# Forward pass through gated delta rule, sparse attention and state space layers

A Trainium2 kernel in raw Bass, and a series of changes to it. Each change is traced through the code, then its result is given.

The kernel keeps activations transposed in `hT` and `uT`, and the Sync engine streams weight slots through the four-deep `ring`. The Tensor engine multiplies them into PSUM banks, the Scalar engine evicts and applies functions, the Vector engine does norms, residual adds and elementwise work, and GpSimd prepares pooled values and distance biases. The attention part runs over 64 entries of `UNITS` as a software pipeline: `scores`, `shift`, exponential, `weigh`, `turn`, copy into `probT`, `values` and `finish`. Every order between engines is a hand-written semaphore count, and large buffers such as `bigA`, `bigB` and `small` are reused by later stages under different views. The state space part follows, with its tables built mostly on the Vector engine and moved through transposes, DMAs and matmuls.

## The inputs

The reference program's inputs, by name, type and shape:

~~~text
x: float32 [1, 512, 1024]
norm_mix: float32 [1, 1024]
w_in: float32 [1, 1024, 2568]
conv_w: float32 [1, 4, 1536]
w_pool: float32 [1, 4, 128, 128]
pool_scale: float32 [1, 512]
a_log: float32 [1, 4]
dt_bias: float32 [1, 4]
gdn_norm: float32 [1, 128]
w_out: float32 [1, 1024, 1024]
norm_mlp: float32 [1, 1024]
w_up: float32 [1, 1024, 4096]
w_down: float32 [1, 4096, 1024]
norm_final: float32 [1024]
l0_norm_2: float32 [1024]
l0_w_in_2: float32 [1024, 3632]
l0_cmp_k_pe_2: float32 [32, 64]
l0_cmp_k_w1_2: float32 [2048, 256]
l0_cmp_k_w2_2: float32 [256, 64]
l0_cmp_v_pe_2: float32 [32, 64]
l0_cmp_v_w1_2: float32 [2048, 256]
l0_cmp_v_w2_2: float32 [256, 64]
l0_w_out_2: float32 [1024, 1024]
l1_norm_2: float32 [1024]
l1_w_in_2: float32 [1024, 2048]
l1_log_dt_2: float32 [64]
l1_lambda_re_2: float32 [64, 64]
l1_lambda_im_2: float32 [64, 64]
l1_b_re_2: float32 [64, 64, 16]
l1_b_im_2: float32 [64, 64, 16]
l1_c_re_2: float32 [64, 16, 64]
l1_c_im_2: float32 [64, 16, 64]
l1_d_2: float32 [64, 16]
l1_w_glu_2: float32 [1024, 2048]
l1_w_out_2: float32 [1024, 1024]
l2_norm_2: float32 [1024]
l2_w_in_2: float32 [1024, 3632]
l2_cmp_k_pe_2: float32 [32, 64]
l2_cmp_k_w1_2: float32 [2048, 256]
l2_cmp_k_w2_2: float32 [256, 64]
l2_cmp_v_pe_2: float32 [32, 64]
l2_cmp_v_w1_2: float32 [2048, 256]
l2_cmp_v_w2_2: float32 [256, 64]
l2_w_out_2: float32 [1024, 1024]
l3_norm_2: float32 [1024]
l3_w_in_2: float32 [1024, 2048]
l3_log_dt_2: float32 [64]
l3_lambda_re_2: float32 [64, 64]
l3_lambda_im_2: float32 [64, 64]
l3_b_re_2: float32 [64, 64, 16]
l3_b_im_2: float32 [64, 64, 16]
l3_c_re_2: float32 [64, 16, 64]
l3_c_im_2: float32 [64, 16, 64]
l3_d_2: float32 [64, 16]
l3_w_glu_2: float32 [1024, 2048]
l3_w_out_2: float32 [1024, 1024]
final_norm_2: float32 [1024]
~~~

## The kernel

This version passes the check below. Parts that the changes do not touch are left out, as marked.

~~~python
import numpy as np
import concourse.bass as bass
from concourse import mybir
from contextlib import ExitStack
STOP = 99
D = 1024
T = 512
KT = D // 128
TT = T // 128
EPS = 1e-6
NEG = -1e30
NHG = 4
CH = 64
NCH = T // CH
FT = 4 * D // 128
PAD = 16
PW = T + PAD
CONV = 4
NH = 16
NG = 4
DH = 64
CMPB, CMPS = 32, 16
NCMP = (T - CMPB) // CMPS + 1
SG = 64
SC = 16
SP = 64
FR = 8
NC8 = T // FR
NPAIR = SG // 2
SLOTS = dict(inp=20, out=8, up=32, down=32, nsa=16, val=4, zed=8, nout=8, sin=16, glu=16, sout=8)
TILES = dict(inp=20, out=8, up=32, down=8, nsa=16, val=4, zed=8, nout=8, sin=16, glu=16, sout=8)
def bases(counts):
    at, out = 0, {}
    for name, n in counts.items():
        out[name] = at
        at += n
    return out, at
# ... lines 38 to 40 left out
TWO_PI = [6.28125, _mid, 2 * np.pi - 6.28125 - _mid]
PI32 = float(np.nextafter(np.float32(np.pi), np.float32(0)))
ROUND = 1.5 * 2.0 ** 23
CONST_W = dict(ident=128, ones=128, cumsum=128, block=128, half=256, maskneg=128, neg16=128,
               low32=128, low64=128, dist=512, cdist=TT * NCMP, cmask=TT * NCMP, slope=NH,
               invcount=4 * PAD)
CONST_AT, NCONST = bases(CONST_W)
PARAM_W = dict(norm_mix=8, norm_mlp=8, norm_final=8, l0_norm=8, l1_norm=8, final_norm=8,
               conv=12 * CONV, pool_scale=4, gdn_norm=1, a_log=16, dt_bias=16, kpe=CMPB, vpe=CMPB,
               d_skip=8, log_dt=NPAIR, lre=NPAIR, lim=NPAIR)
PARAM_AT, NPARAM = bases(PARAM_W)
def build(nc, A, out_dram):
    f32 = mybir.dt.float32
    ALU = mybir.AluOpType
    ACT = mybir.ActivationFunctionType
    AX = mybir.AxisListType
    i32 = mybir.dt.int32
    ctx = ExitStack()
    with ctx:
        def sb(name, shape):
            return ctx.enter_context(nc.sbuf_tensor(name, shape, f32))
        def sem(name):
            return ctx.enter_context(nc.semaphore(name))
# ... lines 64 to 66 left out
        RING = 4
# ... lines 68 to 74 left out
        ps = ctx.enter_context(nc.psum_tensor("ps", [128, 8, 512], f32))
        def const(name):
            a = CONST_AT[name]
            return consts[:, a:a + CONST_W[name]]
        def param(name):
            a = PARAM_AT[name]
            return params[:, a:a + PARAM_W[name]]
        def view(t, at, *dims):
            n = int(np.prod(dims))
            v = t[:, at:at + n]
            if len(dims) == 2:
                return v.rearrange("p (a b) -> p a b", b=dims[1])
            if len(dims) == 3:
                return v.rearrange("p (a b c) -> p a b c", b=dims[1], c=dims[2])
            return v
# ... lines 90 to 94 left out
        GA = TT * NHG * 128
# ... lines 96 to 106 left out
        nalog = small[:, 256:272]
        egl = small[:, 272:304]
        Sst = view(mixT[:, :, :].rearrange("p a b -> p (a b)"), 4 * T, 2, 512)
        vnew = mixT[:, 6, :]
        l2n = mixT[:, 4:6, :]
        sqb = urr
        gdnO = view(uflat, 0, NHG, T)
        w_pool = view(bigB, 0, 4, 128)
        ptmp = [bigB[:, 1024:1024 + PW], bigB[:, 2048:2048 + PW]]
        pooled = view(bigB, 4096, 4, T)
        eps_ap, one_ap = small[:, 304:305], small[:, 305:306]
        nsT = view(bigA, 0, 16, T)
        zsT = view(bigA, 8192, KT, T)
# ... lines 120 to 122 left out
        vcmp = bigA[0:NCMP, 16384:16384 + NG * DH]
        w1 = [bigB[:, 0:8192], bigB[:, 8192:16384]]
        w2 = [mixT[:, 6, 0:128], mixT[:, 6, 128:256]]
        w_gate = mixT[:, 7, 0:384]
        hid = [view(mixT[:, 5, :], 256 * i, 2, 2, 2 * NCMP) for i in range(2)]
        gate = small[:, 308:500].rearrange("p (t b h) -> p t b h", b=3, h=NH)
        pcT = bigB[0:NCMP, 0:NH * T].rearrange("p (h q) -> p h q", q=T)
        pc = [view(bigB, 13312 + i * 496, NH, NCMP) for i in range(TT)]
        dsl = view(bigB, 8192, 2, 512)
        prob = view(bigB, 9216, 2, 2, 512)
        probT = view(bigB, 11264, 2, 2, 512)
        cm, cs_ = small[:, 500:516], small[:, 516:532]
        amax = small[:, 532:536].rearrange("p (u b) -> p u b", b=2)
        anmax = small[:, 536:540].rearrange("p (u b) -> p u b", b=2)
        asum = small[:, 540:544].rearrange("p (u b) -> p u b", b=2)
        UNITS = [(t, half, qt) for t in range(KT) for half in range(2) for qt in range(TT)]
        suP = view(bigA, 0, KT, T)
        szT = view(bigA, 4096, KT, T)
        uc = view(bigA, 8192, SG, NC8)
        wri = [view(bigA, 12288 + 2048 * i, NPAIR, NC8) for i in range(2)]
        yF = view(bigA, 12288, KT, T)
        ptab = [view(bigA, 12288 + 288 * i, 9, NPAIR) for i in range(4)]
        pk = [bigA[:, 13440 + 32 * i:13472 + 32 * i] for i in range(16)]
        BWT = [view(bigB, 4096 * i, NPAIR, 128) for i in range(2)]
        Tm = view(bigB, 0, SG // 2, 128)
        Kl = bigB[0:SC, 4096:8192].rearrange("p (g c) -> p g c", c=128)
        Eri = [view(bigB, 8192 + 2048 * i, NPAIR, NC8) for i in range(2)]
        tmpS = [bigB[:, 12288 + 1024 * i:13312 + 1024 * i] for i in range(2)]
        rho = view(bigB, 12288, NPAIR, NC8)
        rot = [bigB[:, 2048 * i:2048 * i + 2048] for i in range(2)]
        bc = [view(bigB, 14336 + 512 * i, NPAIR, SC) for i in range(4)]
        CA = [view(uflat, 0, NPAIR, 128), view(mixT[:, :, :].rearrange("p a b -> p (a b)"), 0, NPAIR, 128)]
        prev = [view(bigA, 13984 + 256 * i, NPAIR, FR) for i in range(2)]
        mag = view(bigA, 14496, 9, NPAIR)
        mag8 = small[:, 308:340]
        rK = [small[:, 340 + 32 * i:372 + 32 * i] for i in range(6)]
        baS = [mixT[:, 2 * i:2 * i + 2, :].rearrange("p a b -> p (a b)") for i in range(2)]
        sg = view(bigB, 0, 2, T)
        gprod = view(bigB, 1024, 2, T)
        s_w1 = [sem("cmp_w1k_loaded"), sem("cmp_w1v_loaded")]
# ... lines 163 to 212 left out
        block = ctx.enter_context(nc.Block())
        ROUNDS = ["attn", "attnT", "ktok", "vtok", "gram", "AT", "A2", "A2T", "R2", "A4", "A4T", "R4",
                  "A8", "R8", "X32", "Y32", "R32", "X64", "Y64", "R64", "val", "kcT"]
        def hd(x, tt, h):
            return x[:, tt, h * 128:(h + 1) * 128]
        @block.sync
        def _(sp):
            for j in range(RING):
                sp.dma_start(ring[:, j, :], A["wstream"][j]).then_inc(slot_loaded[j], 16)
            with sp.Fori(1, {1: 20, 2: 20, 3: 20, 4: 92, 5: 128}.get(STOP, NSLOT) // RING) as m:
                for j in range(RING):
                    sp.wait_ge(slot_used, m * RING + j - RING + 1)
                    sp.dma_start(ring[:, j, :], A["wstream"][m * RING + j]).then_inc(slot_loaded[j], 16)
            if STOP < 99:
                for q in (s_wab, s_wpool, s_param, s_const):
                    sp.wait_ge(q, 16)
        @block.tensor
        def _(pe):
            def rms_pe(n):
                for k in range(KT):
                    pe.wait_ge(rms_sq, n * KT + k + 1)
                    i = pe.matmul(ps[:, 4, :], ones, uT[:, k, :], start=k == 0, stop=k == KT - 1)
                i.then_inc(rms_sum, 1)
            def tile_group(name, m, first=False, rhs=None):
                rhs = uT if rhs is None else rhs
                for j in range(4):
                    pe.wait_ge(slot_loaded[j], (m + SLOT0[name] // 4 + 1) * 16)
                    if not first:
                        pe.wait_ge(tile_evicted, m * 4 + TILE0[name] + j - 3)
                    for k in range(KT):
                        i = pe.matmul(ps[:, j, :], ring[:, j, k * 128:(k + 1) * 128], rhs[:, k, :],
                                      start=k == 0, stop=k == KT - 1)
                    i.then_inc(slot_used, 1)
            def linear(name, peeled=False, rhs=None):
                lo = 0
                if peeled:
                    tile_group(name, 0, first=True, rhs=rhs)
                    lo = 1
                with pe.Fori(lo, TILES[name] // 4) as m:
                    tile_group(name, m, rhs=rhs)
            pe.wait_ge(s_const, 16)
            rms_pe(0)
            pe.wait_ge(rms_out, KT)
            linear("inp", peeled=True)
            if STOP <= 1:
                return
            pe.wait_ge(s_wab, 16)
            for tt in range(TT):
                for k in range(KT):
                    i = pe.matmul(ps[:, 5, tt * 8:(tt + 1) * 8], uT[:, k, tt * 128:(tt + 1) * 128],
                                  w_ab[:, k * 8:(k + 1) * 8], start=k == 0, stop=k == KT - 1)
            i.then_inc(ab_ready, 1)
            pe.wait_ge(s_wpool, 16)
            for g in range(4):
                pe.wait_ge(pooled_done, g + 1)
                pe.wait_ge(tile_evicted, TILES["inp"])
                pe.matmul(ps[:, g, :], w_pool[:, g, :], pooled[:, g, :], start=True, stop=True).then_inc(pool_mm, 1)
            for i in range(8):
# ... lines 271 to 273 left out
                if i >= 2:
                    pe.wait_ge(l2_std, i - 1)
                pe.matmul(ps[:, 4 + i % 2, :], ones, uT[:, i, :], start=True, stop=True).then_inc(l2_sum, 1)
            pe.wait_ge(gate_b, 2)
            pe.wait_ge(pool_out, 4)
# ... lines 279 to 294 left out
            def qk(i, tt, h):
                return qkvT[:, i * 4 + h, tt * 128:(tt + 1) * 128]
# ... lines 297 to 336 left out
            if STOP <= 3:
                return
            pe.wait_ge(rnd_ev, 4 * len(ROUNDS))
            pe.wait_ge(qd_done, TT)
            for c in range(NCH):
                tt, half = c // 2, c % 2
                P = slice(64 * half, 64 * half + 64)
                S = Sst[:, c % 2, :]
# ... lines 345 to 406 left out
            for x in range(2):
# ... lines 408 to 411 left out
                for ht in range(2):
                    for l in range(CMPB):
                        for half in range(2):
                            P = slice(64 * half, 64 * half + 64)
# ... lines 416 to 435 left out
            for tt in range(TT):
                if tt >= 2:
                    pe.wait_ge(cs_x, tt - 1)
                for t in range(KT):
                    for half in range(2):
                        P = slice(64 * half, 64 * half + 64)
# ... lines 442 to 444 left out
            for tt in range(TT):
                pe.wait_ge(cs_p, tt + 1)
                for b in range(4):
# ... lines 448 to 450 left out
                    for h in range(4):
                        i = pe.transpose(ps[0:NCMP, 4 + n % 2, h * 128:(h + 1) * 128], pc[tt][:, b * 4 + h, :], ident)
                    i.then_inc(cs_t, 1)
            pe.wait_ge(cs_ev, 16)
            def scores(u):
                t, half, qt = UNITS[u]
                P = slice(64 * half, 64 * half + 64)
                W = (qt + 1) * 128
                if u >= 2:
                    pe.wait_ge(at_s, u - 1)
                for b in range(2):
                    i = pe.matmul(ps[:, u % 2 * 2 + b, 0:W], nsT[P, t, qt * 128:(qt + 1) * 128],
                                  nsT[P, 12 + 2 * b + t // 4, 0:W], start=True, stop=True)
                i.then_inc(at_qk, 1)
            def turn(u):
                t, half, qt = UNITS[u]
                pe.wait_ge(at_p, u + 1)
                if u >= 1:
                    pe.wait_ge(at_ev, u)
                for b in range(2):
                    for kt in range(qt + 1):
                        i = pe.transpose(ps[:, 4 + b, kt * 128:(kt + 1) * 128], prob[:, u % 2, b, kt * 128:(kt + 1) * 128], ident)
                i.then_inc(at_t, 1)
            def values(u):
                t, half, qt = UNITS[u]
                pe.wait_ge(at_ev, u + 1)
                if t >= 2 and half == 0 and qt == 0:
                    pe.wait_ge(at_o, t - 1)
                o = ps[64 * half:64 * half + 64, 6 + t % 2, qt * 128:(qt + 1) * 128]
                g = t // 4 * 2 + half
                for b in range(2):
                    for kt in range(qt + 1):
                        pe.matmul(o, vtok[:, kt, b * 256 + g * DH:b * 256 + (g + 1) * DH],
                                  probT[:, u % 2, b, kt * 128:(kt + 1) * 128], start=b == 0 and kt == 0, stop=False)
                pe.matmul(o, vcmp[:, g * DH:(g + 1) * DH], pcT[:, half * 8 + t, qt * 128:(qt + 1) * 128],
                          start=False, stop=True).then_inc(at_v, 1)
            for n in range(len(UNITS) + 2):
                if n < len(UNITS):
                    scores(n)
                if 1 <= n <= len(UNITS):
                    turn(n - 1)
                if n >= 2:
                    values(n - 2)
            pe.wait_ge(at_o, KT)
            linear("nout", rhs=mixT)
            if STOP <= 5:
                return
            rms_pe(4)
            pe.wait_ge(rms_out, 5 * KT)
            linear("sin")
            for c in range(4):
                pe.wait_ge(ba_done, c + 1)
                for ri in range(2):
                    for q in range(2):
                        if c or ri:
                            pe.wait_ge(bt_ev, c * 4 + ri * 2 + q - 1)
                        for g in range(4):
                            i = pe.transpose(ps[:, 4 + q, g * 128:(g + 1) * 128],
                                             baS[ri][:, (q * 4 + g) * 128:(q * 4 + g + 1) * 128], ident)
                        i.then_inc(bt_mm, 1)
            pe.wait_ge(uc_in, 64 * 16)
# ... lines 512 to 522 left out
            for part in range(2):
# ... lines 524 to 526 left out
                for n in range(4):
# ... lines 528 to 530 left out
                    for q in range(4):
                        for half in range(2):
                            pair = m * 4 + q
                            P = slice(64 * half, 64 * half + 64)
# ... lines 535 to 544 left out
                for n in range(2):
# ... lines 546 to 548 left out
                    for q in range(8):
                        for half in range(2):
                            pair = m * 8 + q
                            g = 2 * pair + half
                            P = slice(64 * half, 64 * half + 64)
# ... lines 554 to 558 left out
                            i = pe.matmul(o, CA[1][P, pair, :], wri[1][P, pair, 0:NC8 - 1], start=False, stop=True)
                    i.then_inc(y_mm, 1)
            pe.wait_ge(y_g, KT)
            linear("glu")
# ... lines 563 to 566 left out
        def _(act):
            count = [0]
            def own(i):
                count[0] += 1
                i.then_inc(acc_, 1)
                act.wait_ge(acc_, count[0])
            act.dma_start(hT[:, :, :], A["x"]).then_inc(s_x, 16)
            act.dma_start(consts[:, :], A["consts"]).then_inc(s_const, 16)
            act.dma_start(params[:, :], A["params"]).then_inc(s_param, 16)
            act.dma_start(w_ab, A["w_ab"]).then_inc(s_wab, 16)
            act.dma_start(bigB[:, 0:512], A["w_pool"]).then_inc(s_wpool, 16)
            def rms_act(n):
                for k in range(KT):
                    act.activation(uT[:, k, :], hT[:, k, :], ACT.Square).then_inc(rms_sq, 1)
                act.wait_ge(rms_sum, n + 1)
                act.activation(rms[:, :], ps[:, 4, :], ACT.Sqrt, scale=1.0 / D, bias=eps_ap).then_inc(rms_std, 1)
            act.wait_ge(s_x, 16)
            act.wait_ge(pads0, 3)
            rms_act(0)
            def evict(name, lo, hi, f):
                with act.Fori(lo // 4, hi // 4) as m:
                    for j in range(4):
                        act.wait_ge(slot_used, m * 4 + SLOT0[name] + j + 1)
                        f(m * 4 + j, ps[:, j, :]).then_inc(tile_evicted, 1)
# ... lines 591 to 597 left out
            for g in range(4):
                act.wait_ge(pool_mm, g + 1)
                act.activation(mixT[:, g, :], ps[:, g, :], ACT.Copy, scale=param("pool_scale")[:, g:g + 1]).then_inc(pool_out, 1)
            act.wait_ge(conv_silu, 8)
            act.wait_ge(ab_ready, 1)
            act.wait_ge(conv_silu, 12)
            for i in range(8):
                act.activation(uT[:, i, :], qkvT[:, i, :], ACT.Square).then_inc(l2_sq, 1)
            for i in range(8):
                act.wait_ge(l2_sum, i + 1)
                if i >= 2:
                    act.wait_ge(l2_out, i - 1)
                act.activation(l2n[:, i % 2, :], ps[:, 4 + i % 2, :], ACT.Sqrt, bias=eps_ap).then_inc(l2_std, 1)
            act.wait_ge(gate_b, 1)
            own(act.activation(ge, ga, ACT.Exp, scale=-1.0))
            act.activation(gl, ge, ACT.Ln, bias=one_ap).then_inc(gate_a, 1)
            act.activation(nalog, param("a_log"), ACT.Exp).then_inc(gate_a, 1)
            act.activation(bta.rearrange("p (t h) -> p t h", h=4), abS[:, :, 4:8], ACT.Sigmoid).then_inc(gate_a, 1)
            act.wait_ge(gate_b, 4)
            act.activation(eg, ps[:, 0, 0:16], ACT.Exp).then_inc(gate_a, 1)
            act.activation(egl, ps[:, 0, 32:64], ACT.Exp).then_inc(gate_a, 1)
            act.activation(ekd, gl, ACT.Exp).then_inc(gate_a, 1)
            for tt in range(TT):
                act.wait_ge(row_dec, tt + 1)
# ... lines 622 to 624 left out
            for tt in range(TT):
                act.wait_ge(row_mm, tt + 1)
                act.activation(A4T[:, tt, :], ps[:, 4 + tt, :], ACT.Exp).then_inc(row_exp, 1)
            if STOP <= 3:
                return
            for c in range(NCH):
                act.wait_ge(sc_o, c + 1)
                src = ps[:, 5 + 2 * (c % 2), 0:NHG * CH].rearrange("p (h c) -> p h c", c=CH)
                act.activation(gdnO[:, :, c * CH:(c + 1) * CH], src, ACT.Copy).then_inc(sc_oe, 1)
            act.wait_ge(sc_oe, NCH)
            sq = urr[1].rearrange("p a b -> p (a b)")
            for h in range(NHG):
                act.activation(sq[:, h * T:(h + 1) * T], gdnO[:, h, :], ACT.Square).then_inc(go_sq, 1)
            for h in range(NHG):
                act.wait_ge(go_sum, h + 1)
                act.activation(qkvT[:, h, :], ps[:, h, :], ACT.Sqrt, scale=1.0 / 128, bias=eps_ap).then_inc(go_std, 1)
            act.wait_ge(tile_evicted, TILE0["out"] + 8)
            rms_act(1)
# ... lines 643 to 656 left out
            for tt in range(TT):
                if tt < TT - 1:
                    act.wait_ge(v_done, tt + 1)
                else:
                    act.wait_ge(slot_used, SLOT0["val"] + 4)
                act.activation(vtok[:, tt, :], ps[:, tt, :], ACT.Copy).then_inc(tile_evicted, 1)
            act.wait_ge(g_mm, 1)
            act.activation(small[:, 308:500], ps[:, 5, 0:192], ACT.Sigmoid).then_inc(g_out, 1)
            evict("zed", 0, 8, lambda n, p: act.activation(zsT[:, n, :], p, ACT.Silu))
            for x in range(2):
# ... lines 667 to 671 left out
            for tt in range(TT):
                act.wait_ge(cs_x, tt + 1)
                f = pc[tt].rearrange("p h n -> p (h n)")
                act.wait_ge(cs_sub, tt + 1)
                act.activation(f, f, ACT.Exp).then_inc(cs_exp, 1)
            for n in range(16):
                act.wait_ge(cs_t, n + 1)
                tt, b = n // 4, n % 4
                act.activation(pcT[:, b * 4:b * 4 + 4, tt * 128:(tt + 1) * 128],
                               ps[0:NCMP, 4 + n % 2, :].rearrange("p (h q) -> p h q", q=128), ACT.Copy).then_inc(cs_ev, 1)
            for n in range(len(UNITS) + 1):
                if n < len(UNITS):
                    t, half, qt = UNITS[n]
                    W = (qt + 1) * 128
                    act.wait_ge(at_m, n + 1)
                    for b in range(2):
                        i = act.activation(prob[:, n % 2, b, 0:W], prob[:, n % 2, b, 0:W], ACT.Exp,
                                           bias=anmax[:, n % 2, b:b + 1], accum_out=asum[:, n % 2, b:b + 1])
                    i.then_inc(at_e, 1)
                if n >= 1:
                    u = n - 1
                    W = (UNITS[u][2] + 1) * 128
                    act.wait_ge(at_t, u + 1)
                    if u >= 2:
                        act.wait_ge(at_v, u - 1)
                    act.activation(probT[:, u % 2, :, 0:W], ps[:, 4:6, 0:W], ACT.Copy).then_inc(at_ev, 1)
            if STOP <= 5:
                return
            act.wait_ge(tile_evicted, TILE0["nout"] + 8)
            for x, name in enumerate(("ssm_b_re", "ssm_b_im", "ssm_c_re", "ssm_c_im")):
                act.dma_start(bc[x].rearrange("p g c -> p (g c)"), A[name]).then_inc(s_bc, 16)
            rms_act(4)
            act.activation(pk[0], param("log_dt"), ACT.Exp).then_inc(ssm_a, 1)
            act.wait_ge(ssm_b, 1)
            for k in range(9):
                i = act.activation(mag[:, k, :], pk[1], ACT.Exp, scale=float(k))
            i.then_inc(ssm_a, 1)
            act.activation(pk[6], pk[5], ACT.Sin).then_inc(ssm_a, 1)
            act.activation(pk[7], pk[5], ACT.Sin, scale=0.5).then_inc(ssm_a, 1)
            evict("sin", 0, 8, lambda n, p: act.activation(
                suP[:, n, :].rearrange("p (j c) -> p c j", c=NC8), p.rearrange("p (c j) -> p c j", j=FR), ACT.Copy))
            act.wait_ge(tile_evicted, TILE0["sin"] + 8)
            ucg = uc.rearrange("p (t g) c -> p t g c", g=8)
# ... lines 715 to 718 left out
            for c in range(4):
                for ri in range(2):
                    for q in range(2):
                        act.wait_ge(bt_mm, c * 4 + ri * 2 + q + 1)
                        act.activation(BWT[ri].rearrange("p g c -> p (g c)")[:, (c * 8 + q * 4) * 128:(c * 8 + q * 4 + 4) * 128],
                                       ps[:, 4 + q, :], ACT.Copy).then_inc(bt_ev, 1)
            act.wait_ge(ca_done, 4)
            for n in range(8):
                ri, q = n // 4, n % 4
                act.wait_ge(w_mm, n + 1)
                act.activation(wri[ri].rearrange("p g c -> p (g c)")[:, q * 512:(q + 1) * 512], ps[:, 4 + n % 2, :], ACT.Copy).then_inc(w_ev, 1)
            act.wait_ge(rot_in, 1)
            for part in range(2):
                for n in range(4):
# ... lines 733 to 736 left out
                    act.activation(Kl[:, n * 8:n * 8 + 8, :].rearrange("p (q h) c -> p h q c", h=2),
                                   ps[0:SC, m % 2 * 2:m % 2 * 2 + 2, :].rearrange("p h (q c) -> p h q c", c=128),
                                   ACT.Copy).then_inc(k_ev, 1)
                act.wait_ge(k_ev, (part + 1) * 4)
                act.wait_ge(t_zero, part + 1)
                for j in range(FR):
                    act.dma_start(Tm[16 * j:16 * j + 16, :, 16 * j:128], Kl[:, :, 0:128 - 16 * j]).then_inc(t_in, 16)
                for n in range(2):
                    m = part * 2 + n
                    act.wait_ge(y_mm, m + 1)
                    act.activation(uc[:, m * 16:m * 16 + 16, :].rearrange("p (q h) c -> p h q c", h=2),
                                   ps[:, 4 + n * 2:6 + n * 2, :].rearrange("p h (q c) -> p h q c", c=NC8),
                                   ACT.Copy).then_inc(y_ev, 1)
            act.wait_ge(y_ev, 4)
            for g in range(8):
                for j in range(FR):
                    act.dma_start(yF[16 * g:16 * g + 16, :, j * NC8:(j + 1) * NC8], ucg[16 * j:16 * j + 16, :, g, :]).then_inc(y_in, 16)
            for k in range(KT):
                act.wait_ge(y_d, k + 1)
                act.activation(uT[:, k, :], uT[:, k, :], ACT.Gelu_apprx_tanh).then_inc(y_g, 1)
            with act.Fori(0, 4) as m:
                for x in range(2):
# ... lines 759 to 767 left out
        def _(pool):
            count = [0]
            def own(i):
                count[0] += 1
                i.then_inc(plc, 1)
                pool.wait_ge(plc, count[0])
            pool.memset(projT[:, :, 0:PAD], 0.0).then_inc(pads0, 1)
            pool.memset(small[:, 304:305], EPS).then_inc(pads0, 1)
            pool.memset(small[:, 305:306], 1.0).then_inc(pads0, 1)
            if STOP <= 1:
                return
            pool.wait_ge(pads0, 3)
            pool.wait_ge(s_const, 16)
            for g in range(4):
                pool.wait_ge(tile_evicted, g + 1)
                w, src = 1, projT[:, g, :]
                for d in range(g + 1):
                    dst = ptmp[d % 2]
                    own(pool.tensor_tensor(dst[:, 2 * w - 1:PW], src[:, 2 * w - 1:PW], src[:, w - 1:PW - w], ALU.add))
                    src, w = dst, 2 * w
                mean = ptmp[(g + 1) % 2]
                own(pool.tensor_scalar(mean[:, PAD:PW], src[:, PAD:PW], 1.0 / w, 0.0, ALU.mult, ALU.add))
                own(pool.tensor_tensor(mean[:, PAD:PAD + w], src[:, PAD:PAD + w], const("invcount")[:, g * PAD:g * PAD + w], ALU.mult))
                i = pool.tensor_tensor(pooled[:, g, :], mean[:, PAD:PW], projT[:, g, PAD:PW], ALU.subtract)
                i.then_inc(pooled_done, 1)
                pool.wait_ge(pooled_done, g + 1)
            if STOP <= 4:
                return
            pool.wait_ge(tile_evicted, TILE0["out"] + 8)
            for x, n in enumerate("kv"):
                pool.dma_start(w1[x], A[f"cmp_{n}_w1"]).then_inc(s_w1[x], 16)
                pool.dma_start(w2[x], A[f"cmp_{n}_w2"]).then_inc(s_w2, 16)
            pool.dma_start(w_gate, A["w_gate"]).then_inc(s_wgate, 16)
            pool.wait_ge(cmp_h, 2)
            for n in range(NH):
                t, half = n // 2, n % 2
                if n >= 2:
                    pool.wait_ge(at_s, 4 * (n - 1))
                pool.tensor_scalar(dsl[:, n % 2, :], const("dist"), const("slope")[:, half * 8 + t:half * 8 + t + 1], 0.0,
                                   ALU.mult, ALU.add).then_inc(ds_ready, 1)
        @block.vector
        def _(dve):
            count = [0]
            def own(i):
                count[0] += 1
                i.then_inc(dvc, 1)
                dve.wait_ge(dvc, count[0])
            def rms_dve(n, weight, dst):
                dve.wait_ge(rms_std, n + 1)
                own(dve.reciprocal(rms[:, :], rms[:, :]))
                for k in range(KT):
                    dve.scalar_tensor_tensor(dst[:, k, :], hT[:, k, :], param(weight)[:, k:k + 1], rms[:, :],
                                             ALU.mult, ALU.mult).then_inc(rms_out, 1)
            def residual(name):
                with dve.Fori(0, 2) as m:
                    for j in range(4):
                        per = SLOTS[name] // TILES[name]
                        dve.wait_ge(slot_used, (m * 4 + j + 1) * per + SLOT0[name])
                        dve.tensor_tensor(hT[:, m * 4 + j, :], hT[:, m * 4 + j, :], ps[:, j, :], ALU.add).then_inc(tile_evicted, 1)
            dve.wait_ge(s_param, 16)
            dve.wait_ge(s_x, 16)
            rms_dve(0, "norm_mix", uT)
# ... lines 830 to 832 left out
            with dve.Fori(0, 12) as n:
                dve.wait_ge(tile_evicted, n + 5)
                x = projT[:, n + 4, :]
                y = qkvT[:, n, :]
                dve.tensor_scalar(y, projT[:, n + 4, PAD - 3:PW - 3], cw[:, bass.ds(n * CONV, 1)], None, ALU.mult).then_inc(conv_step, 1)
                for i in range(1, CONV):
                    dve.wait_ge(conv_step, n * 4 + i)
# ... lines 840 to 875 left out
            def masked(dst, tt, mask):
                return dve.tensor_tensor(dst[:, tt, :].rearrange("p (h c) -> p h c", c=128),
                                         Mm[:, tt, :].rearrange("p (h c) -> p h c", c=128),
                                         const(mask).unsqueeze(1).to_broadcast([128, 4, 128]), ALU.mult)
# ... lines 880 to 883 left out
                    def by_head(dst, scalars):
                        for h in range(NHG):
                            i = dve.tensor_scalar(hd(dst, tt, h), p[:, h * 128:(h + 1) * 128],
                                                  scalars[:, tt * 4 + h:tt * 4 + h + 1], None, ALU.mult)
                        return i
# ... lines 889 to 932 left out
            for c in range(NCH):
                tt, half = c // 2, c % 2
                P = slice(64 * half, 64 * half + 64)
# ... lines 936 to 979 left out
            def wide(x):
                return x.unsqueeze(2).to_broadcast([128, NH, NCMP])
# ... lines 982 to 990 left out
            for tt in range(TT):
# ... lines 992 to 994 left out
                own(dve.tensor_reduce(cs_, pc[tt], AX.X, ALU.add))
                own(dve.tensor_scalar(cs_, cs_, 1e-30, None, ALU.max))
                own(dve.reciprocal(cs_, cs_))
                own(dve.tensor_tensor(cs_, cs_, gate[:, tt, 0, :], ALU.mult))
                dve.tensor_tensor(pc[tt], pc[tt], wide(cs_), ALU.mult).then_inc(cs_p, 1)
            def shift(u):
                t, half, qt = UNITS[u]
                W = (qt + 1) * 128
                n = u // 4
                dve.wait_ge(ds_ready, n + 1)
                dve.wait_ge(at_qk, u + 1)
                if u >= 2:
                    dve.wait_ge(at_t, u - 1)
                for b in range(2):
                    i = dve.tensor_tensor_reduce(prob[:, u % 2, b, 0:W], ps[:, u % 2 * 2 + b, 0:W],
                                                 dsl[:, n % 2, 512 - W:512], 1.0, -3e38, ALU.add, ALU.max,
                                                 amax[:, u % 2, b:b + 1])
                i.then_inc(at_s, 1)
                dve.wait_ge(at_s, u + 1)
                dve.tensor_scalar(anmax[:, u % 2, :], amax[:, u % 2, :], -1.0, None, ALU.mult).then_inc(at_m, 1)
            def weigh(u):
                t, half, qt = UNITS[u]
                W = (qt + 1) * 128
                dve.wait_ge(at_e, u + 1)
                own(dve.reciprocal(asum[:, u % 2, :], asum[:, u % 2, :]))
                own(dve.tensor_tensor(asum[:, u % 2, :], asum[:, u % 2, :], gate[:, qt, 1:3, half * 8 + t], ALU.mult))
                for b in range(2):
                    i = dve.tensor_scalar(prob[:, u % 2, b, 0:W], prob[:, u % 2, b, 0:W], asum[:, u % 2, b:b + 1], None, ALU.mult)
                i.then_inc(at_p, 1)
            def finish(t):
                dve.wait_ge(at_v, 8 * (t + 1))
                dve.tensor_tensor(mixT[:, t, :], ps[:, 6 + t % 2, :], zsT[:, t, :], ALU.mult).then_inc(at_o, 1)
            for n in range(len(UNITS) + 1):
                if n < len(UNITS):
                    shift(n)
                if n >= 1:
                    weigh(n - 1)
                if n >= 11 and n % 8 == 3:
                    finish(n // 8 - 1)
            finish(KT - 1)
            residual("nout")
            if STOP <= 5:
                return
            rms_dve(4, "l1_norm", uT)
            dt, x_, lre, th, r_, s1, sh, c1, den, nr, cr, ci, t1, t2 = (
                pk[0], pk[1], pk[2], pk[3], pk[5], pk[6], pk[7], pk[8], pk[9], pk[10], pk[11], pk[12], pk[13], pk[14])
            dve.wait_ge(ssm_a, 1)
            own(dve.tensor_scalar(lre, param("lre"), -1e-4, None, ALU.min))
            own(dve.tensor_tensor(th, param("lim"), dt, ALU.mult))
            own(dve.tensor_tensor(x_, lre, dt, ALU.mult))
            own(dve.tensor_scalar(t1, th, 1.0 / (2 * np.pi), ROUND, ALU.mult, ALU.add))
            own(dve.tensor_scalar(t1, t1, ROUND, None, ALU.subtract))
            own(dve.scalar_tensor_tensor(r_, t1, -TWO_PI[0], th, ALU.mult, ALU.add))
            own(dve.scalar_tensor_tensor(r_, t1, -TWO_PI[1], r_, ALU.mult, ALU.add))
# ... lines 1049 to 1053 left out
            U, V, Pr, Pi = ptab
            def cmul(o_re, o_im, a_re, a_im, b_re, b_im, ta, tb, last=None):
                own(dve.tensor_tensor(ta, a_re, b_re, ALU.mult))
                own(dve.tensor_tensor(tb, a_im, b_im, ALU.mult))
                own(dve.tensor_tensor(o_re, ta, tb, ALU.subtract))
                own(dve.tensor_tensor(ta, a_re, b_im, ALU.mult))
                own(dve.tensor_tensor(tb, a_im, b_re, ALU.mult))
                i = dve.tensor_tensor(o_im, ta, tb, ALU.add)
                if last is None:
                    own(i)
                return i
# ... lines 1065 to 1106 left out
            while m < NC8:
# ... lines 1108 to 1110 left out
                if 2 * m < NC8:
# ... lines 1112 to 1114 left out
                    own(dve.tensor_tensor(rK[0], rK[2], rK[3], ALU.subtract))
                    own(dve.tensor_scalar(rK[1], rK[4], 2.0, None, ALU.mult))
                m *= 2
            for c in range(4):
# ... lines 1119 to 1123 left out
                        dve.tensor_copy(prev[0][:, :, j], Pr[:, FR - 1 - j, :])
                        i = dve.tensor_copy(prev[1][:, :, j], Pi[:, FR - 1 - j, :])
                    own(i)
                else:
                    dve.wait_ge(bt_mm, 4 * c)
                o = [x.rearrange("p (g j c) -> p g j c", g=8, j=FR) for x in baS]
                tv = [x.rearrange("p (g j c) -> p g j c", g=8, j=FR) for x in tmpS]
                i = cmul(o[0], o[1], pp[0], pp[1], bb[0], bb[1], *tv, last=True)
                i.then_inc(ba_done, 1)
                dve.wait_ge(ba_done, c + 1)
            dve.wait_ge(slot_used, SLOT0["sin"] + 16)
            dve.wait_ge(bt_mm, 16)
            for c in range(4):
                gs = slice(c * 8, c * 8 + 8)
                cc = [bc[2 + q][:, gs, :].unsqueeze(2).to_broadcast([128, 8, FR, SC]) for q in range(2)]
                pp = [p[:, 1:9, gs].rearrange("p k g -> p g k").unsqueeze(3).to_broadcast([128, 8, FR, SC]) for p in (Pr, Pi)]
                o = [CA[q][:, gs, :].rearrange("p g (k c) -> p g k c", c=SC) for q in range(2)]
                tv = [x.rearrange("p (g j c) -> p g j c", g=8, j=FR) for x in tmpS]
                own(dve.tensor_tensor(tv[0], pp[0], cc[0], ALU.mult))
# ... lines 1143 to 1161 left out
            dve.memset(Tm, 0.0).then_inc(t_zero, 1)
            own(dve.tensor_tensor_scan(wf[0], flat(rho), wf[0], 0.0, ALU.mult, ALU.add))
            own(dve.tensor_tensor_scan(wf[1], flat(rho), wf[1], 0.0, ALU.mult, ALU.add))
            own(dve.tensor_tensor(flat(rho), wf[1], Ef[1], ALU.mult))
            own(dve.tensor_tensor(Ef[1], wf[0], Ef[1], ALU.mult))
            own(dve.tensor_tensor(wf[0], wf[0], Ef[0], ALU.mult))
            own(dve.tensor_tensor(wf[1], wf[1], Ef[0], ALU.mult))
            own(dve.tensor_tensor(wf[0], wf[0], flat(rho), ALU.subtract))
            dve.tensor_tensor(wf[1], wf[1], Ef[1], ALU.add).then_inc(x_done, 1)
            dve.wait_ge(y_mm, 2)
            dve.memset(Tm, 0.0).then_inc(t_zero, 1)
            dve.wait_ge(y_in, 64 * 16)
            for k in range(KT):
                o = uT[:, k, :].rearrange("p (c j) -> p j c", j=FR)
                u_ = suP[:, k, :].rearrange("p (j c) -> p j c", c=NC8)
                y_ = yF[:, k, :].rearrange("p (j c) -> p j c", c=NC8)
                dve.scalar_tensor_tensor(o, u_, param("d_skip")[:, k:k + 1], y_, ALU.mult, ALU.add).then_inc(y_d, 1)
            with dve.Fori(0, 4) as m:
                for x in range(2):
                    dve.wait_ge(glu_s, m * 2 + x + 1)
# ... lines 1182 to 1184 left out
            residual("sout")
            rms_dve(5, "final_norm", hT)
def constants():
    p, c = np.arange(128)[:, None], np.arange(128)[None, :]
    same = p // CH == c // CH
    t = {}
    t["ident"] = p == c
    t["ones"] = np.ones((128, 128))
    t["cumsum"] = same & (p <= c)
# ... lines 1194 to 1211 left out
def slots(w):
    k, m = w.shape
    return w.reshape(k // 128, 128, m // 128, 128).transpose(2, 1, 0, 3).reshape(m // 128, 128, k)
def by_partition(v):
    return v.reshape(-1, 128).T
def tall(w):
    return w.reshape(-1, 128, w.shape[1]).transpose(1, 0, 2).reshape(128, -1)
def lay_out(i):
# ... lines 1220 to 1252 left out
    t = dict(norm_mix=by_partition(i["norm_mix"]), norm_mlp=by_partition(i["norm_mlp"]),
# ... lines 1254 to 1257 left out
             a_log=np.broadcast_to(np.tile(i["a_log"][0], TT), (128, 16)),
             dt_bias=np.broadcast_to(np.tile(i["dt_bias"][0], TT), (128, 16)),
# ... lines 1260 to 1265 left out
HEAD_ORDER = [(2 * gp + g2) * 4 + r for gp in range(2) for r in range(4) for g2 in range(2)]
HALF_ORDER = HEAD_ORDER[0::2] + HEAD_ORDER[1::2]
def kernel(**inputs):
    from concourse import bacc
    from concourse.bass_utils import run_bass_kernel_spmd
    nc = bacc.Bacc("TRN2", target_bir_lowering=False, num_devices=1)
    arrays = lay_out({n: np.asarray(v) for n, v in inputs.items()})
    A = {n: nc.dram_tensor(n, v.shape, mybir.dt.from_np(v.dtype), kind="ExternalInput").ap() for n, v in arrays.items()}
    out = nc.dram_tensor("out", (128, KT, T), mybir.dt.float32, kind="ExternalOutput").ap()
    build(nc, A, out)
    r = run_bass_kernel_spmd(nc, [arrays], core_ids=[0])
    y = r.results[0]["out"]
    return y.transpose(1, 0, 2).reshape(D, T).T.reshape(1, T, D)
~~~

## The check

Each version is built for the chip and then run in the instruction-level simulator with its race detector on. The run must end, and the outputs must be finite and agree with the reference within bounds. A version can fail by a data race (a PSUM bank conflict among them), a semaphore race, a deadlock, NaN or inf, wrong values, a read of memory that it has not written, or a refusal by the build. The simulator fills memory that was never written with NaN and refuses most reads of bytes that still belong to an earlier tile.

## Change 1, to the kernel above

~~~diff
--- before.py
+++ after.py
@@ -129,12 +129,12 @@
         pcT = bigB[0:NCMP, 0:NH * T].rearrange("p (h q) -> p h q", q=T)
         pc = [view(bigB, 13312 + i * 496, NH, NCMP) for i in range(TT)]
         dsl = view(bigB, 8192, 2, 512)
-        prob = view(bigB, 9216, 2, 2, 512)
-        probT = view(bigB, 11264, 2, 2, 512)
+        prob = view(bigB, 9216, 3, 2, 512)
+        probT = view(bigB, 12288, 3, 2, 512)
         cm, cs_ = small[:, 500:516], small[:, 516:532]
-        amax = small[:, 532:536].rearrange("p (u b) -> p u b", b=2)
-        anmax = small[:, 536:540].rearrange("p (u b) -> p u b", b=2)
-        asum = small[:, 540:544].rearrange("p (u b) -> p u b", b=2)
+        amax = small[:, 532:538].rearrange("p (u b) -> p u b", b=2)
+        anmax = small[:, 538:544].rearrange("p (u b) -> p u b", b=2)
+        asum = small[:, 544:550].rearrange("p (u b) -> p u b", b=2)
         UNITS = [(t, half, qt) for t in range(KT) for half in range(2) for qt in range(TT)]
         suP = view(bigA, 0, KT, T)
         szT = view(bigA, 4096, KT, T)
@@ -469,7 +469,7 @@
                     pe.wait_ge(at_ev, u)
                 for b in range(2):
                     for kt in range(qt + 1):
-                        i = pe.transpose(ps[:, 4 + b, kt * 128:(kt + 1) * 128], prob[:, u % 2, b, kt * 128:(kt + 1) * 128], ident)
+                        i = pe.transpose(ps[:, 4 + b, kt * 128:(kt + 1) * 128], prob[:, u % 3, b, kt * 128:(kt + 1) * 128], ident)
                 i.then_inc(at_t, 1)
             def values(u):
                 t, half, qt = UNITS[u]
@@ -481,16 +481,16 @@
                 for b in range(2):
                     for kt in range(qt + 1):
                         pe.matmul(o, vtok[:, kt, b * 256 + g * DH:b * 256 + (g + 1) * DH],
-                                  probT[:, u % 2, b, kt * 128:(kt + 1) * 128], start=b == 0 and kt == 0, stop=False)
+                                  probT[:, u % 3, b, kt * 128:(kt + 1) * 128], start=b == 0 and kt == 0, stop=False)
                 pe.matmul(o, vcmp[:, g * DH:(g + 1) * DH], pcT[:, half * 8 + t, qt * 128:(qt + 1) * 128],
                           start=False, stop=True).then_inc(at_v, 1)
-            for n in range(len(UNITS) + 2):
+            for n in range(len(UNITS) + 3):
                 if n < len(UNITS):
                     scores(n)
-                if 1 <= n <= len(UNITS):
-                    turn(n - 1)
-                if n >= 2:
-                    values(n - 2)
+                if 2 <= n <= len(UNITS) + 1:
+                    turn(n - 2)
+                if n >= 3:
+                    values(n - 3)
             pe.wait_ge(at_o, KT)
             linear("nout", rhs=mixT)
             if STOP <= 5:
@@ -679,22 +679,22 @@
                 tt, b = n // 4, n % 4
                 act.activation(pcT[:, b * 4:b * 4 + 4, tt * 128:(tt + 1) * 128],
                                ps[0:NCMP, 4 + n % 2, :].rearrange("p (h q) -> p h q", q=128), ACT.Copy).then_inc(cs_ev, 1)
-            for n in range(len(UNITS) + 1):
+            for n in range(len(UNITS) + 2):
                 if n < len(UNITS):
                     t, half, qt = UNITS[n]
                     W = (qt + 1) * 128
                     act.wait_ge(at_m, n + 1)
                     for b in range(2):
-                        i = act.activation(prob[:, n % 2, b, 0:W], prob[:, n % 2, b, 0:W], ACT.Exp,
-                                           bias=anmax[:, n % 2, b:b + 1], accum_out=asum[:, n % 2, b:b + 1])
+                        i = act.activation(prob[:, n % 3, b, 0:W], prob[:, n % 3, b, 0:W], ACT.Exp,
+                                           bias=anmax[:, n % 3, b:b + 1], accum_out=asum[:, n % 3, b:b + 1])
                     i.then_inc(at_e, 1)
-                if n >= 1:
-                    u = n - 1
+                if n >= 2:
+                    u = n - 2
                     W = (UNITS[u][2] + 1) * 128
                     act.wait_ge(at_t, u + 1)
-                    if u >= 2:
-                        act.wait_ge(at_v, u - 1)
-                    act.activation(probT[:, u % 2, :, 0:W], ps[:, 4:6, 0:W], ACT.Copy).then_inc(at_ev, 1)
+                    if u >= 3:
+                        act.wait_ge(at_v, u - 2)
+                    act.activation(probT[:, u % 3, :, 0:W], ps[:, 4:6, 0:W], ACT.Copy).then_inc(at_ev, 1)
             if STOP <= 5:
                 return
             act.wait_ge(tile_evicted, TILE0["nout"] + 8)
@@ -1003,23 +1003,23 @@
                 n = u // 4
                 dve.wait_ge(ds_ready, n + 1)
                 dve.wait_ge(at_qk, u + 1)
-                if u >= 2:
-                    dve.wait_ge(at_t, u - 1)
+                if u >= 3:
+                    dve.wait_ge(at_t, u - 2)
                 for b in range(2):
-                    i = dve.tensor_tensor_reduce(prob[:, u % 2, b, 0:W], ps[:, u % 2 * 2 + b, 0:W],
+                    i = dve.tensor_tensor_reduce(prob[:, u % 3, b, 0:W], ps[:, u % 2 * 2 + b, 0:W],
                                                  dsl[:, n % 2, 512 - W:512], 1.0, -3e38, ALU.add, ALU.max,
-                                                 amax[:, u % 2, b:b + 1])
+                                                 amax[:, u % 3, b:b + 1])
                 i.then_inc(at_s, 1)
                 dve.wait_ge(at_s, u + 1)
-                dve.tensor_scalar(anmax[:, u % 2, :], amax[:, u % 2, :], -1.0, None, ALU.mult).then_inc(at_m, 1)
+                dve.tensor_scalar(anmax[:, u % 3, :], amax[:, u % 3, :], -1.0, None, ALU.mult).then_inc(at_m, 1)
             def weigh(u):
                 t, half, qt = UNITS[u]
                 W = (qt + 1) * 128
                 dve.wait_ge(at_e, u + 1)
-                own(dve.reciprocal(asum[:, u % 2, :], asum[:, u % 2, :]))
-                own(dve.tensor_tensor(asum[:, u % 2, :], asum[:, u % 2, :], gate[:, qt, 1:3, half * 8 + t], ALU.mult))
+                own(dve.reciprocal(asum[:, u % 3, :], asum[:, u % 3, :]))
+                own(dve.tensor_tensor(asum[:, u % 3, :], asum[:, u % 3, :], gate[:, qt, 1:3, half * 8 + t], ALU.mult))
                 for b in range(2):
-                    i = dve.tensor_scalar(prob[:, u % 2, b, 0:W], prob[:, u % 2, b, 0:W], asum[:, u % 2, b:b + 1], None, ALU.mult)
+                    i = dve.tensor_scalar(prob[:, u % 3, b, 0:W], prob[:, u % 3, b, 0:W], asum[:, u % 3, b:b + 1], None, ALU.mult)
                 i.then_inc(at_p, 1)
             def finish(t):
                 dve.wait_ge(at_v, 8 * (t + 1))
@@ -1029,7 +1029,7 @@
                     shift(n)
                 if n >= 1:
                     weigh(n - 1)
-                if n >= 11 and n % 8 == 3:
+                if n >= 12 and n % 8 == 4:
                     finish(n // 8 - 1)
             finish(KT - 1)
             residual("nout")
~~~

The change gives `prob`, `probT`, `amax`, `anmax` and `asum` three slots instead of two, moves `probT` to 12288 and runs `turn`, the `probT` copy, `values` and `finish` one step later. Two things are to be checked: whether the enlarged `prob` and `probT` take only bytes of `bigB` whose earlier users, such as `pc`, have finished, and whether the waits on `at_t`, `at_v`, `at_p` and `at_ev` protect every slot reuse and can all be met.

`prob` ends at 9216 + 3 * 1024 = 12288 and `probT` covers 12288 to 15360, over the four `pc` blocks at 13312 to 15296. The last readers of `pc` are the transposes that increment `cs_t`, each behind a `cs_p` wait. The Scalar engine waits for `cs_t` up to 16 in its `pcT` loop before its first copy into `probT`, so `pc` is finished with.

`shift(u)` waits for `at_t` u - 2, so `turn(u - 3)` has read the `prob` slot. That `turn` waited on `at_p` and its `weigh` on `at_e`, which also frees `anmax` and `asum`. The copy waits for `at_v` u - 2, so `values(u - 3)` has left the `probT` slot. `turn(u)` waits for `at_p` u + 1 and for `at_ev` u, which frees banks 4 and 5.

With 64 units, copy 63 runs in Scalar pass 65 and `values(63)` in Tensor pass 66. Up to t = 6 `finish(t)` stands in Vector pass 8t + 12, and `finish(KT - 1)` follows the loop, while `values(8t + 7)` runs in Tensor pass 8t + 10 and needs `weigh` only through Vector pass 8t + 9. Every wait can be met.

Verdict: it passes the check.

Result: the version passed the check.

## Change 2, on top of change 1

~~~diff
--- before.py
+++ after.py
@@ -1016,10 +1016,10 @@
                 t, half, qt = UNITS[u]
                 W = (qt + 1) * 128
                 dve.wait_ge(at_e, u + 1)
-                own(dve.reciprocal(asum[:, u % 3, :], asum[:, u % 3, :]))
-                own(dve.tensor_tensor(asum[:, u % 3, :], asum[:, u % 3, :], gate[:, qt, 1:3, half * 8 + t], ALU.mult))
+                own(dve.reciprocal(asum[:, u % 2, :], asum[:, u % 2, :]))
+                own(dve.tensor_tensor(asum[:, u % 2, :], asum[:, u % 2, :], gate[:, qt, 1:3, half * 8 + t], ALU.mult))
                 for b in range(2):
-                    i = dve.tensor_scalar(prob[:, u % 3, b, 0:W], prob[:, u % 3, b, 0:W], asum[:, u % 3, b:b + 1], None, ALU.mult)
+                    i = dve.tensor_scalar(prob[:, u % 2, b, 0:W], prob[:, u % 2, b, 0:W], asum[:, u % 2, b:b + 1], None, ALU.mult)
                 i.then_inc(at_p, 1)
             def finish(t):
                 dve.wait_ge(at_v, 8 * (t + 1))
~~~

The change makes `weigh` index `asum` and `prob` by `u % 2`, while `shift`, the Scalar engine's exponential and `turn` index by `u % 3`. Two things are to be checked: whether `weigh(u)` scales the slots of `prob` and `asum` that the exponential filled for unit `u`, and whether the waits on `at_e` and `at_p` order its accesses against every other engine's use of those slots.

The exponential of unit `n` writes its sums to `asum` slot `n % 3` and its results to `prob` slot `n % 3`. `weigh(0)` and `weigh(1)` still find slots 0 and 1. `weigh(2)` takes slot 2 % 2 = 0, although unit 2's sums and exponentials are in slot 2. Slot 0 is at that moment the slot of unit 3, since 3 % 3 = 0.

In Vector pass 3 the order is `shift(3)`, then `weigh(2)`. `shift(3)` ends with the `anmax` instruction that raises `at_m` to 4, and that is all the exponential of unit 3 waits for. The next Vector instruction is the reciprocal in `weigh(2)`, which waits for `at_e` 3, the exponential of unit 2, and then rewrites `asum` slot 0. The exponential of unit 3 writes `asum` slot 0 through `accum_out`. `at_p` is awaited only by `turn`, on the Tensor engine, so nothing orders these two writes to `small`.

Unit 2 would also reach `turn(2)` unscaled, a wrong value. The race comes first, because it is met during the loop and values are compared only at the end.

Verdict: it fails with a data race.

Result: the version failed with a data race.

~~~text
RaceCondition: Single-core race (core 0)
WRITE(small) without proper synchronization with prior op WRITE(small) which is DVE instruction #422, but this WRITE is only synchronized with DVE instructions through #421.
Prior Instruction I-6188 : DVE Reciprocal wait:S[att_exp]>=3 out=[dt.float32@small_set+544:[[704, 128], [1, 2]]] in=[dt.float32@small_set+544:[[704, 128], [1, 2]]]  update:S[dve_chain]++1
Current Instruction I-4498 : ACT Activation wait:S[att_max]>=4 out=[dt.float32@bigB_set+9216:[[16384, 128], [1, 512]], dt.float32@small_set+544:[[704, 128], [1, 1]]] in=[dt.float32@bigB_set+9216:[[16384, 128], [1, 512]], dt.float32@small_set+538:[[704, 128], [1, 1]], 1, 0] func=ActivationFunctionType.Exp 
~~~

## Change 3, to the kernel above

~~~diff
--- before.py
+++ after.py
@@ -1130,7 +1130,6 @@
                 tv = [x.rearrange("p (g j c) -> p g j c", g=8, j=FR) for x in tmpS]
                 i = cmul(o[0], o[1], pp[0], pp[1], bb[0], bb[1], *tv, last=True)
                 i.then_inc(ba_done, 1)
-                dve.wait_ge(ba_done, c + 1)
             dve.wait_ge(slot_used, SLOT0["sin"] + 16)
             dve.wait_ge(bt_mm, 16)
             for c in range(4):
~~~

The change removes the Vector engine's wait on `ba_done` at the end of each pass of the loop that fills `baS`. Two things are to be checked: whether the `bt_mm` wait in the next pass orders its writes to `tmpS` and `baS` after the previous pass's last `cmul` instruction, and whether the `bt_mm` wait of 16 after the loop does the same for the `CA` loop's writes to `tmpS`.

The last instruction of `cmul` reads both `tmpS` blocks, writes `baS[1]` and carries the `ba_done` increment. On the Tensor engine, pass `c` begins with `pe.wait_ge(ba_done, c + 1)` and then raises `bt_mm` once for each of 2 * 2 groups, so 4 per pass. `bt_mm` can thus reach 4 * c only if the Tensor engine has seen `ba_done` at c, which means that the last `cmul` instruction of pass c - 1 has completed. The Vector engine's `dve.wait_ge(bt_mm, 4 * c)` stands before the `cmul` of pass `c`, from the second pass on. It also covers the transposes that read `baS`: the Trainium skill's page "TensorE: Matmul & The Clock Gate" states that matmuls complete in program order, and the transposes are matmuls.

After the loop, `dve.wait_ge(bt_mm, 16)` needs all four Tensor passes, and the fourth waited for `ba_done` 4. The last `cmul` instruction of pass 3 is therefore complete before the `CA` loop writes `tv[0]`, a view of `tmpS`.

The `own` chain is unaffected, because that last instruction increments `ba_done` and not `dvc`, and `ba_done` still reaches 4 for the Tensor engine.

Verdict: it passes the check.

Result: the version passed the check.
